# A change to a kernel

A Trainium2 kernel in raw Bass. Each change is traced through the code before it is run; then its result is given, and at the end why.

## The inputs

From the reference program:

~~~python
D_MODEL = 1024
BATCH = 1
SEQ = 256
DEPTH = 2
DEC_BATCH = 8
DEC_SEQ = 8
PAST_LEN = 2048
PAGE_SIZE = 128
N_EVEN = (DEPTH + 1) // 2
N_ODD = DEPTH // 2
RET_HEADS = 4
RET_DK = D_MODEL // 8
RET_DV = D_MODEL // 8
ML_HEADS = 4
ML_DK = D_MODEL // 8
ML_DV = D_MODEL // 8
ML_CONV = 4
HG_HEADS = 8
HG_DK = D_MODEL // 8
HG_DV = D_MODEL // 8
D_FF = 2816
N_EXPERTS = 8
TOP_K = 2
D_FF_EXPERT = 2816
RET_CHUNK = 128
ML_CHUNK = 128
HG_CHUNK = 16
ROPE_BASE = 10000.0
EPS = 1e-6
FORGET_BIAS_LO = 3.0
FORGET_BIAS_HI = 6.0
RET_W = RET_HEADS * RET_DV
ML_W = ML_HEADS * ML_DV
HG_W = HG_HEADS * HG_DV
AB_SPLITS = (RET_HEADS * RET_DK, RET_HEADS * RET_DK, RET_W, RET_W,
             ML_HEADS * ML_DK, ML_HEADS * ML_DK, ML_W, ML_W, ML_HEADS, ML_HEADS)
AB_IN = sum(AB_SPLITS)
C_SPLITS = (HG_HEADS * HG_DK, HG_HEADS * HG_DK, HG_W, HG_W)
C_IN = sum(C_SPLITS)
kernel_name = 'hybrid_retnet_mlstm_hgrn2_moe_step'
~~~

The reference program's inputs, by name, type and shape:

~~~text
x_prompt: float32 [1, 256, 1024]
x_sample: float32 [8, 8, 1024]
state_ret: float32 [1, 8, 4, 128, 128]
state_mlstm_c: float32 [1, 8, 4, 128, 128]
state_mlstm_n: float32 [1, 8, 4, 128]
state_mlstm_m: float32 [1, 8, 4]
state_conv: float32 [1, 8, 3, 1024]
state_hgrn: float32 [1, 8, 8, 128, 128]
ln_mix: float32 [2, 1024]
ln_ffn: float32 [2, 1024]
ln_final: float32 [1024]
w_in_ab: float32 [1, 1024, 4104]
b_gates_ab: float32 [1, 8]
conv_w_ab: float32 [1, 4, 1024]
conv_b_ab: float32 [1, 1024]
ret_gn: float32 [1, 512]
ml_gn: float32 [1, 512]
w_out_ab: float32 [1, 1024, 1024]
w_in_c: float32 [1, 1024, 4096]
hg_lower: float32 [2, 1024]
hg_gn: float32 [1, 1024]
w_out_c: float32 [1, 1024, 1024]
w_ffn_gate: float32 [1, 1024, 2816]
w_ffn_up: float32 [1, 1024, 2816]
w_ffn_down: float32 [1, 2816, 1024]
w_router: float32 [1, 1024, 8]
b_router: float32 [1, 8]
w_moe_gate: float32 [1, 8, 1024, 2816]
w_moe_up: float32 [1, 8, 1024, 2816]
w_moe_down: float32 [1, 8, 2816, 1024]
~~~

## The kernel

This version passes the check below. Parts that the changes do not touch are left out, as marked.

~~~python
import math
from contextlib import ExitStack
import numpy as np
import concourse.bass as bass
from concourse import mybir
F32 = mybir.dt.float32
I32 = mybir.dt.int32
F32R = mybir.dt.float32r
ALU = mybir.AluOpType
ACT = mybir.ActivationFunctionType
AX = mybir.AxisListType
P = 128
D = 1024
KD = D // P
TP = 256
NB, TS = 8, 8
SMP = NB * TS
NT = TP + SMP
BLK = [(0, 128), (128, 128), (256, 64)]
H4 = 4
HG = 8
DH = 128
# ... lines 23 to 31 left out
FC = 256
NFC = FF // FC
UNIT = 2048
DSTAGE = 2
DSPLIT = 2
NST = 3
CH = 512
NCH = 6
CHW = [CH] * 5 + [FC]
# ... lines 41 to 50 left out
GROUP = {"rq": 0, "rk": 1, "rv": 2, "rg": 3, "mq": 4, "mk": 5, "mv": 6, "mo": 7}
AB_STEPS = [(w.rstrip("0123456789"), int("0" + w.lstrip("abcdefghijklmnopqrstuvwxyz_"))) for w in """
# ... lines 53 to 65 left out
    mo2 state5 score6 finish5
    mo3 shift7 weigh6
    rg0 state6 score7 finish6 center0 center1
# ... lines 69 to 74 stand in the diff
for _name, _width in (("ident", P), ("ones", P), ("inv_d", P), ("eps", 1), ("pick", 16), ("center", P),
                      ("cos", NT), ("sin", NT), ("decay", H4 * 320), ("qdec", H4 * SMP), ("kdec", 3 * H4),
                      ("mmask", 192), ("reset", NT), ("minrow", NT), ("level", 7 * P),
# ... lines 78 to 89 left out
def constants():
# ... lines 91 to 103 left out
    half = DH // 2
# ... lines 105 to 133 left out
    put("reset", np.tile(np.where(start, 0.0, 1.0), (P, 1)))
    put("minrow", np.tile(np.where(start, -3e38, 3e38), (P, 1)))
    level = np.zeros((P, 7, P))
# ... lines 137 to 148 left out
def trunk_kernel(nc, A, O):
    with ExitStack() as ctx:
        def sb(name, shape, dt=F32):
            return ctx.enter_context(nc.sbuf_tensor(name, shape, dt))
        sems = {}
        def S(name):
            if name not in sems:
                sems[name] = ctx.enter_context(nc.semaphore(name))
            return sems[name]
        banks = [ctx.enter_context(nc.psum_tensor(f"bank{i}", [P, 512], F32)) for i in range(8)]
        base = -(-nc.sbuf_base // 32) * 32
        RING = (DSTAGE + 2 * DSPLIT) * UNIT
        ring = sb("ring", [P, RING])
        hT = sb("hT", [P, KD, NT])
        arena = sb("arena", [P, 26880])
        AT_RING, AT_HT, AT_ARENA = 0, RING, RING + KD * NT
        def parts(name, at, *shape):
            assert at % 8 == 0
            return nc.alloc_sbuf_tensor_at(name, [P, *shape], F32R, offset=base + 4 * at)
# ... lines 168 to 176 left out
        def C(name, rows=P):
            a, w = CONST[name]
            return cst[0:rows, a:a + w]
        def prow(name, k):
            return prm[:, PRM[name] + k:PRM[name] + k + 1]
        ident = C("ident")
# ... lines 183 to 185 left out
        def region(at, *shape):
            n = math.prod(shape)
            v = arena[:, at:at + n]
            if len(shape) == 1:
                return v
            if len(shape) == 2:
                return v.rearrange("p (a b) -> p a b", b=shape[1])
            return v.rearrange("p (a b c) -> p a b c", b=shape[1], c=shape[2])
# ... lines 194 to 199 stand in the diff
        VX = region(14592, NB // 2, DH)
        XC = region(15616, 4, XW)
        CV = region(17004, 2, CW)
# ... lines 203 to 205 left out
        EM = region(25072, 2, NT)
        ROW = region(25712, 3, NT)
        SQH = {"hn0": [region(15616 + NT * u if u < 6 else 20480 + NT * (u - 6), NT) for u in range(KD)],
# ... lines 209 to 217 stand in the diff
        NN = region(4224, P)
        CT = region(20256, KD, 27)
        CO = arena[0:27, 16480:16480 + D]
        CARRY = region(26672, KD, 24)
        FTH, FTL = parts("ff_hi", AT_ARENA, FT, NT), parts("ff_lo", AT_ARENA + FT * NT, FT, NT)
        NSG = 4
        SG = region(14080, NSG, NT)
# ... lines 225 to 232 stand in the diff
        AN, SL = region(6144, CH), region(6656, CH)
        AT_AT = {c: 2 * CH if c == NCH - 1 else CH * (c % 2) for c in range(NCH)}
        ATH, ATL = parts("at_hi", AT_ARENA + 7680, 2 * CH + FC), parts("at_lo", AT_ARENA + 8960, 2 * CH + FC)
# ... lines 236 to 262 left out
        step = -1
# ... lines 264 to 271 left out
        LB = small[:, 128:136]
        OMLB = small[:, 136:144]
        LBT = small[:, 144:168].rearrange("p (a b) -> p a b", b=8)
        QE = small[:, 168:296].rearrange("p (a b) -> p a b", b=SMP)
# ... lines 276 to 281 left out
        ES = C("decay")[:, 0:HG * SMP].rearrange("p (h n) -> p h n", n=SMP)
# ... lines 283 to 315 left out
        w_oc = A["w_out_c"][0].rearrange("(k p) n -> p k n", p=P)
        w_fg = A["w_ffn_gate"][0].rearrange("(k p) n -> p k n", p=P)
        w_fu = A["w_ffn_up"][0].rearrange("(k p) n -> p k n", p=P)
# ... lines 319 to 325 stand in the diff
        NDENSE = len(plan)
        place = {key: n for n, key in enumerate(plan)}
        dense_landed = [S(f"dense_landed_{s}") for s in range(DSTAGE)]
# ... lines 329 to 345 left out
        def after_fill(eng, name):
            kind, n = ticket[name]
            eng.wait_ge(filled[kind], n + 1)
        def after_empty(eng, name):
            kind, n = ticket[name]
            eng.wait_ge(emptied[kind], n + 1)
        def halves(X, j):
            m = 1 << j
            if j >= 3:
                w = X[:, :, 0:TP]
                if j == 7:
                    return w[:, :, 0:P], w[:, :, P:TP], w[:, :, P - 1:P]
                w = w.rearrange("p h (n m) -> p h n m", m=2 * m)
                return w[:, :, :, 0:m], w[:, :, :, m:2 * m], w[:, :, :, m - 1:m]
            w = X.rearrange("p h (n m) -> p (h n) m", m=2 * m)
            return w[:, :, 0:m], w[:, :, m:2 * m], w[:, :, m - 1:m]
        block = ctx.enter_context(nc.Block())
        @block.tensor
        def _(pe):
            mm = nc.tensor.matmul
            def open_bank(kind, ahead=0):
                n = count[kind] + ahead
                if n >= 4:
                    pe.wait_ge(emptied[kind], n - 3)
                return bank_of(kind, n)
            def close_bank(kind, ins, name):
                assert name not in ticket
                ticket[name] = (kind, count[kind])
                count[kind] += 1
                ins.then_inc(filled[kind], 1)
            def need_unit(*key):
                n = place[key]
                pe.wait_ge(S("dense_split"), n + 1)
                return unit_view(n, DWH), unit_view(n, DWL)
            def used_unit(key, kind, name):
                unit_read[place[key]] = (filled[kind], ticket[name][1] + 1)
# ... lines 382 to 385 left out
            def gemm_tile(w, cols, src, kind, name, ks, ready=None):
                b = open_bank(kind)
                for k in range(ks):
                    if ready is not None:
                        pe.wait_ge(S(ready), k + 1)
                    ins = product3(b[:, 0:NT], [x[:, k, cols:cols + P] for x in w], [x[:, k, :] for x in src],
                                   k == 0, k == ks - 1)
                close_bank(kind, ins, name)
            def token_tiles(w, src, key, tag):
                for i, (t0, tn) in enumerate(BLK):
                    b = open_bank("dve")
                    for k in range(KD):
                        ins = product3(b[0:tn, 0:256], [x[:, k, t0:t0 + tn] for x in src], [x[:, k, :] for x in w],
                                       k == 0, k == KD - 1)
                    close_bank("dve", ins, (tag, key[2], i))
                used_unit(key, "dve", (tag, key[2], 2))
# ... lines 402 to 405 left out
            def group_tiles(src, c, ready):
                for half in range(2):
                    key = ("ab", c, half)
# ... lines 409 to 424 left out
            def group_tokens(src, c, tag):
                for half in range(2):
                    key = ("ab", c, half)
# ... lines 428 to 455 left out
            def head_scales(tag):
                b = open_bank("act")
                for u in range(KD):
                    if tag == "hn0":
                        after_empty(pe, ("cen", u))
                    else:
                        pe.wait_ge(S("hn1_squares"), u + 1)
# ... lines 463 to 505 left out
            def weigh(b, left, probs, right, states):
# ... lines 507 to 511 left out
                for s in range(NB):
                    ins = mm(b[:, TP + s * TS:TP + (s + 1) * TS], states[:, s, :], right[:, s * TS:(s + 1) * TS],
                             start=False, stop=(s == NB - 1), skip_group_check=True)
                return ins
# ... lines 516 to 522 stand in the diff
                close_bank("dve", ins, ("num", layer, u))
                if layer == 0 and u >= H4:
                    b = open_bank("dve")
                    pe.wait_ge(S("qn"), u - H4 + 1)
                    ins = weigh(b, lambda i: ones[0:BLK[i][1], :], probs, WPS[:, u % 2, :], None)
                    close_bank("dve", ins, ("den", u))
            def state(layer, u):
# ... lines 530 to 540 left out
                pe.wait_ge(S(f"vx{layer}"), u + 1)
# ... lines 542 to 579 left out
            for name, u in AB_STEPS:
# ... lines 581 to 584 left out
                elif name in ("mq", "mk", "mo", "rg"):
                    key = ("ab", GROUP[name], u // 2)
# ... lines 587 to 589 left out
                elif name == "mv":
                    key = ("ab", GROUP[name], u)
                    token_tiles(need_unit(*key), HA, key, ("V", 0, 1))
# ... lines 593 to 630 left out
            for f in range(FT):
                key = ("ffn", f // 2, f % 2)
# ... lines 633 to 636 left out
            for m in range(KD):
                b = open_bank("dve")
                for half in range(2):
# ... lines 640 to 646 left out
                    if half == 0:
                        ins.then_inc(S("fd_half_used"), 1)
                        unit_read[place[("fd", m, 0)]] = (S("fd_half_used"), m + 1)
                close_bank("dve", ins, ("fd", m))
# ... lines 651 to 660 stand in the diff
                            at = slice(i * P, (i + 1) * P)
                            ins = mm(b[:, (2 * j + i) * P:(2 * j + i + 1) * P], K[:, h + j, at], Q[:, h + j, at],
# ... lines 663 to 722 stand in the diff
            pe.wait_ge(S("router_in"), 32)
            b = open_bank("act")
# ... lines 725 to 752 left out
            def spread():
                for g in range(2):
                    for m in range(4):
                        at = slice((4 * g + m) * P, (4 * g + m + 1) * P)
# ... lines 757 to 762 left out
            with pe.Fori(0, rounds) as it:
                def gate_up(c, q):
# ... lines 765 to 772 left out
                    ks = UNIT // n
                    for j in range(ks):
                        k = ks * q + j
                        for h in range(n // 512):
                            at = slice(h * 512, (h + 1) * 512)
# ... lines 778 to 780 left out
                def turn(c):
# ... lines 782 to 785 left out
                def down(c, r):
# ... lines 787 to 793 left out
                    for j in range(2):
                        ff = slice(AT_AT[c] + (2 * r + j) * P, AT_AT[c] + (2 * r + j + 1) * P)
                        for g in range(2):
                            at = slice(g * 512, (g + 1) * 512)
# ... lines 798 to 820 left out
        def _(sp):
# ... lines 822 to 825 left out
            def load_dense(n):
                if n >= DSTAGE:
                    sp.wait_ge(S("dense_split"), n - DSTAGE + 1)
                key, c, half = plan[n]
                v = unit_view(n, DST)
                sem = dense_landed[n % DSTAGE]
                if key == "ffn":
                    at = slice(c * FC + half * P, c * FC + half * P + P)
# ... lines 834 to 919 left out
        def _(act):
            tick = {"n": 0}
            act_step = S("act_step")
            def step(ins):
                tick["n"] += 1
                ins.then_inc(act_step, 1)
                return tick["n"]
            def take(name):
                after_fill(act, name)
                kind, n = ticket[name]
                assert kind == "act"
                return bank_of("act", n)
            def free(ins):
                ins.then_inc(emptied["act"], 1)
# ... lines 934 to 944 left out
            def split_dense():
                n = next(split, None)
                if n is None:
                    return
                act.wait_ge(dense_landed[n % DSTAGE], 32 * (n // DSTAGE + 1))
                if n >= DSPLIT:
                    act.wait_ge(*unit_read[n - DSPLIT])
                fn(unit_flat(n, DWH), unit_flat(n, DST), ACT.Copy).then_inc(S("dense_hi"), 1)
# ... lines 953 to 1032 left out
            def prompt_state(layer, u):
                b = take(("sp", layer, u))
                if u + 8 * layer >= 2:
                    act.wait_ge(S(f"sp_stored_{u % 2}"), 16 * ((u + 8 * layer) // 2))
                ins = fn(SPO[:, u % 2, :], b[:, 0:DH], ACT.Copy)
                if layer == 0 and u >= H4:
                    ins = fn(NRAW[:, u - H4, :], b[:, DH:DH + 9], ACT.Copy)
                free(ins)
                out = O["hg_p"] if layer else O["ret_p"] if u < H4 else O["mc_p"]
                after_empty(act, ("sp", layer, u))
                act.dma_start(out[0, 0, u if layer else u % H4], SPO[:, u % 2, :]).then_inc(S(f"sp_stored_{u % 2}"), 16)
# ... lines 1044 to 1122 left out
            for f in range(FT + 1):
# ... lines 1124 to 1128 left out
                if f > 0:
                    after_empty(act, ("fu", f - 1))
                    fn(FTH[:, f - 1, :], SG[:, (f - 1) % NSG, :], ACT.Copy).then_inc(S("ff_hi"), 1)
                if f < FT:
                    split_dense()
            for k in range(KD):
                split_dense()
                split_dense()
                squares("n2", lambda k: after_empty(act, ("fd", k)), (k,))
            act.wait_ge(S("lb_max"), 1)
# ... lines 1139 to 1176 stand in the diff
            root("n3")
            act.wait_ge(S("router_in"), 32)
            free(fn(LGT, take("logit_rows")[0:NE, 0:NT], ACT.Identity, bias=brt[:, 0:1]))
# ... lines 1180 to 1184 left out
            def split_high(done, p, k):
# ... lines 1186 to 1188 left out
                fn(WH[SLOT_OF[p]][:, :], STAGE[:, s, :], ACT.Copy).then_inc(S("unit_hi"), 1)
            def tokens_high(k):
                for g in range(2):
                    act.wait_ge(S("xg_full"), k + g + 1)
                    hi = XGH[:, 4 * g:4 * g + 4, :].rearrange("p k n -> p (k n)")
                    fn(hi, banks[g][:, :], ACT.Copy).then_inc(S("xg_high"), 1)
# ... lines 1195 to 1197 left out
            fn(GATE[:, :, :], GATE[:, :, :], ACT.Exp).then_inc(S("router_exp"), 1)
# ... lines 1199 to 1201 left out
            with act.Fori(0, rounds) as it:
                def silu(c):
# ... lines 1204 to 1207 left out
                    fn(SL[:, 0:n], banks[2 * (c % 2)][:, 0:n], ACT.Silu).then_inc(S("silu_done"), 1)
                def turned(c):
                    act.wait_ge(S("t_full"), it * NCH + c + 1)
                    n = CHW[c]
                    fn(ATH[:, AT_AT[c]:AT_AT[c] + n], banks[6 + c % 2][:, 0:n], ACT.Copy).then_inc(S("at_hi"), 1)
# ... lines 1213 to 1234 left out
            fn(SS[:, 0:1], C("eps"), ACT.Sqrt).then_inc(S("first_written"), 1)
            for i, (t0, tn) in enumerate(BLK):
# ... lines 1237 to 1239 left out
                fn(SS[0:tn, i:i + 1], SS[0:tn, i:i + 1], ACT.Sqrt, scale=1.0 / D, bias=C("eps", tn)).then_inc(
# ... lines 1241 to 1245 left out
        def _(dve):
# ... lines 1247 to 1249 left out
            def step(ins):
                tick["n"] += 1
                ins.then_inc(dve_step, 1)
                dve.wait_ge(dve_step, tick["n"])
            def take(name):
                after_fill(dve, name)
                kind, n = ticket[name]
                assert kind == "dve"
                return bank_of("dve", n)
            def free(ins):
                ins.then_inc(emptied["dve"], 1)
            split = iter(range(NDENSE))
            def split_dense():
                n = next(split, None)
                if n is None:
                    return
                dve.wait_ge(S("dense_hi"), n + 1)
                v.tensor_tensor(unit_flat(n, DWL), unit_flat(n, DST), unit_flat(n, DWH).bitcast(F32),
                                ALU.subtract).then_inc(S("dense_split"), 1)
# ... lines 1269 to 1309 left out
                    free(v.tensor_copy(V[0:tn, i, 512 * c:512 * (c + 1)], take((("V", 0, c), i))[0:tn, :]))
            def values(layer, c, half):
                at = 512 * c + 256 * half
                for i, (t0, tn) in enumerate(BLK):
                    free(v.tensor_copy(V[0:tn, i, at:at + 256], take((("V", layer, c), half, i))[0:tn, 0:256]))
# ... lines 1315 to 1320 left out
                step(v.tensor_tensor_scan(B_R, C("reset", H4), Z_R, 0.0, ALU.mult, ALU.add))
# ... lines 1322 to 1359 left out
            def new_states(layer, u, scale):
                slot = ST[:, u % NST]
                for g in range(2):
                    b = take(("ss", layer, u, g))
                    for s in range(4):
                        q = 4 * g + s
                        ins = v.scalar_tensor_tensor(out=slot[:, q, :], in0=slot[:, q, :], scalar=scale(q),
                                                     in1=b[:, s * DH:(s + 1) * DH], op0=ALU.mult, op1=ALU.add)
                    free(ins)
# ... lines 1369 to 1498 left out
            for f in range(FT + 1):
# ... lines 1500 to 1503 left out
                if f == FT // 2:
                    for i in range(NST):
                        dve.wait_ge(S(f"state_out_{i}"), 16 * len(range(i, KD, NST)))
                if f > 0:
                    dve.wait_ge(S("ff_hi"), f)
                    v.tensor_tensor(FTL[:, f - 1, :], SG[:, (f - 1) % NSG, :], FTH[:, f - 1, :].bitcast(F32),
                                    ALU.subtract).then_inc(S("ff_ready"), 1)
# ... lines 1511 to 1519 left out
            v.tensor_tensor(LBT[:, 1, :], bound[:, 1, :], LBT[:, 2, :], ALU.subtract).then_inc(S("lb_max"), 1)
# ... lines 1521 to 1523 left out
            step(v.tensor_tensor(LB, LBT[:, 1, :], LBT[:, 2, :], ALU.mult))
            step(v.tensor_scalar(OMLB, LB, -1.0, 1.0, ALU.mult, ALU.add))
# ... lines 1526 to 1625 stand in the diff
            projected_out("oc")
            normed("n3", "ln_ffn", 8, hT)
# ... lines 1628 to 1645 left out
            v.tensor_tensor(GATE[:, :, :], LG[:, :, :], V1[:, :].unsqueeze(2).to_broadcast([P, 3, NE]),
                            ALU.subtract).then_inc(S("router_diff"), 1)
# ... lines 1648 to 1664 left out
            v.tensor_scalar(IDX[:, :, :], ROW_OF[:, :, :], -1.0, None, ALU.add).then_inc(S("rows_known"), 1)
# ... lines 1666 to 1670 left out
            v.tensor_scalar(NIT[0:1, 0:1], RND[0:1, 3:4], float(NE), None, ALU.add).then_inc(S("rounds_known"), 1)
            def split_low(hi, p):
                s, w = STAGE_OF[p], SLOT_OF[p]
                dve.wait_ge(S("unit_hi"), hi)
                v.tensor_tensor(WL[w][:, :], STAGE[:, s, :], WH[w][:, :].bitcast(F32), ALU.subtract).then_inc(
                    S("unit_split"), 1)
            def tokens_low(k):
                for g in range(2):
                    dve.wait_ge(S("xg_high"), k + g + 1)
                    hi, lo = [X[:, 4 * g:4 * g + 4, :].rearrange("p k n -> p (k n)") for X in (XGH, XGL)]
                    v.tensor_tensor(lo, banks[g][:, :], hi.bitcast(F32), ALU.subtract).then_inc(S("xg_low"), 1)
# ... lines 1682 to 1695 left out
            with dve.Fori(0, rounds) as it:
# ... lines 1697 to 1703 left out
                def turned(c):
                    dve.wait_ge(S("at_hi"), it * NCH + c + 1)
                    at = slice(AT_AT[c], AT_AT[c] + CHW[c])
# ... lines 1707 to 1718 left out
            for i, (t0, tn) in enumerate(BLK):
                dve.wait_ge(S(f"second_in_{i}"), 16)
                dve.wait_ge(S("x_rows"), i + 1)
                for g in range(2):
                    at = slice(g * 512, (g + 1) * 512)
# ... lines 1724 to 1742 left out
        def _(pool):
# ... lines 1744 to 1754 left out
            def load_state(layer, u):
                pool.dma_start(ST[:, u % NST], src_of(layer, u).rearrange("b k v -> k b v")).then_inc(
                    S(f"state_in_{layer}_{u % NST}"), 16)
            def store_state(layer, u):
                after_empty(pool, ("ss", layer, u, 1))
                pool.dma_start(dst_of(layer, u).rearrange("b k v -> k b v"), ST[:, u % NST]).then_inc(
                    S(f"state_out_{u % NST}"), 16)
            def spread(layer, u):
                if u >= 1:
                    after_fill(pool, ("ss", layer, u - 1, 1))
                v1 = V[0:SMP, 2, u * DH:(u + 1) * DH].unsqueeze(1).to_broadcast([SMP, NB // 2, DH])
                m = C("hmask", SMP).unsqueeze(2).to_broadcast([SMP, NB // 2, DH])
                g.tensor_tensor(VX[0:SMP], v1, m, ALU.mult).then_inc(S(f"vx{layer}"), 1)
# ... lines 1768 to 1777 left out
            stored = [0] * NST
# ... lines 1779 to 1784 left out
            for name, u in AB_STEPS:
                if name in ("mq", "mk"):
                    conv_tail(4 * (GROUP[name] - 4) + u)
                elif name == "silu" and u >= 4:
                    pool.wait_ge(S("conv_silu"), u + 1)
                    g.tensor_scalar(K[:, u, :], K[:, u, :], DH ** -0.5, None, ALU.mult).then_inc(S("keys_scaled"), 1)
                elif name == "weigh":
# ... lines 1792 to 1796 left out
                    if 1 <= u <= KD - NST:
                        pool.wait_ge(S(f"state_out_{(u - 1) % NST}"), 16 * stored[(u - 1) % NST])
                        load_state(0, u - 1 + NST)
                    spread(0, u)
# ... lines 1801 to 1824 stand in the diff
                after_empty(pool, ("hn", i, 1))
                for j in range(2):
# ... lines 1827 to 1836 left out
            for s in range(NST):
                pool.wait_ge(S(f"state_out_{s}"), 16 * stored[s])
# ... lines 1839 to 1855 left out
    ins = {name[3:]: nc.dram_tensor(name, a.shape, F32, kind="ExternalInput").ap() for name, a in arrays.items()}
# ... lines 1857 to 1860 left out
~~~

## The check

Each version is built for the chip and then run in the instruction-level simulator with its race detector on. The run must end, and the outputs must be finite and agree with the reference within bounds. A version can fail by a data race, a semaphore race, a deadlock, NaN or inf, wrong values, a read of memory that it has not written, or a refusal by the build. The simulator fills memory that was never written with NaN and refuses most reads of bytes that still belong to an earlier tile.

## Change 1, to the kernel above

~~~diff
--- before.py
+++ after.py
@@ -69,6 +69,29 @@
     rg1 weigh7 center2 center3 gate0 gate1
     rg2 state7 finish7 center4 center5 gate2
     rg3 gate3 center6 n_out center7
+""".split()]
+C_GROUP = {"f": 2, "q": 0, "g": 6}
+C_STEPS = [(w.rstrip("0123456789"), int("0" + w.lstrip("abcdefghijklmnopqrstuvwxyz_"))) for w in """
+    f0 forget0 f1 forget1 f2 forget2 f3 forget3 ln0
+    q0 scan0 q1 q2 q3
+    f4 la0 f5 la1 f6 la2 f7 la3 sig1
+    q4 forget4 forget5 la4
+    q5 forget6 forget7 ln1 la5
+    q6 scan1 la6
+    q7 la7 silu1
+    v0 la8 end0 lb0 lb1
+    v1 kend0 turn0 lb2 lb3
+    v2 out0 turn1 state0 lb4
+    v3 out1 turn2 state1 lb5
+    g0 out2 lb6
+    g1 turn3 state2 lb7
+    g2 out3 lb8 end1
+    g3 state3 silug0 kend1
+    g4 turn4 gate0
+    g5 out4 turn5 state4 gate1
+    g6 out5 turn6 state5 gate2
+    g7 out6 turn7 state6 gate3 silug1
+    out7 gate4 gate5 gate6 state7 gate7
 """.split()]
 CONST = {}
 _at = 0
@@ -194,6 +217,7 @@
         Q = region(0, KD, NT)
         K = region(2560, KD, NT)
         G = region(5120, KD, NT)
+        GC = region(18176, KD, NT)
         V = region(7680, 3, D)
         ST = region(10752, NST, NB, DH)
         KN = region(13824, 2, 3, DH)
@@ -209,9 +233,9 @@
                "hn1": [region(15616 + NT * u, NT) for u in range(KD)]}
         ROT = region(13824, H4, NT)
         CUM = region(15616, KD, NT)
-        LV = [region(18176, KD, NT), region(20736, KD, NT)]
+        LV = [[region(18176 + (2 * s + i) * 4 * NT, 4, NT) for i in range(2)] for s in range(2)]
         PH = region(23296, HG, 448)
-        OH = region(20736, KD, NT)
+        OH = region(0, KD, NT)
         XN = region(0, 3, D)
         PN = region(3072, P)
         CN = region(3200, D)
@@ -225,8 +249,8 @@
         SQF = {"n1": region(15360, KD, NT), "n2": region(15360, KD, NT),
                "n3": region(7680, KD, NT)}
         HH = parts("h_hi", AT_HT, KD, NT)
-        NX2 = region(10752, KD, NT)
-        HL_A, HL_C, HL_O = parts("h_lo_a", AT_ARENA + 22064, KD, NT), parts("h_lo_c", AT_ARENA + 10752, KD, NT), \
+        NX2 = region(5120, KD, NT)
+        HL_A, HL_C, HL_O = parts("h_lo_a", AT_ARENA + 22064, KD, NT), parts("h_lo_c", AT_ARENA + 5120, KD, NT), \
             parts("h_lo_o", AT_ARENA + 20736, KD, NT)
         HN = region(4096, 3, D)
         XS, YS = region(4096, D), region(5120, D)
@@ -319,7 +343,7 @@
         w_fd = A["w_ffn_down"][0].rearrange("(k p) n -> p k n", p=P)
         AB_ORDER = [0, 1, 2, 4, 5, 6, 7, 3]
         WIDE = (0, 1, 2)
-        C_ORDER = [2, 3, 0, 1, 4, 5, 6, 7]
+        C_ORDER = [2, 0, 3, 1, 4, 5, 6, 7]
         plan = [(kind, c, half) for kind, order in (("ab", AB_ORDER), ("oab", range(2)), ("ffn", range(NFC)),
                                                     ("fd", range(KD)), ("c", C_ORDER), ("oc", range(2)))
                 for c in order for half in range(2)]
@@ -516,7 +540,7 @@
             def outputs(layer, u, probs, probs_ready, right):
                 values = lambda i: V[0:BLK[i][1], i, u * DH:(u + 1) * DH]
                 probs_ready()
-                pe.wait_ge(S(f"qe{layer}"), u + 1)
+                pe.wait_ge(S(f"qe{layer}"), u // 4 + 1 if layer else u + 1)
                 pe.wait_ge(S(f"state_in_{layer}_{u % NST}"), 16 * (u // NST + 1))
                 b = open_bank("dve")
                 ins = weigh(b, values, probs, right, ST[:, u % NST])
@@ -651,10 +675,13 @@
                 used_unit(("fd", m, 1), "dve", ("fd", m))
             rms("n2")
             HC = (HH, HL_C)
-            def same_scores():
-                pe.wait_ge(S("hgrn_k"), HG)
-                after_empty(pe, ("c", 1, 3))
-                for h in range(0, HG, 2):
+            def same_scores(s):
+                pe.wait_ge(S("hgrn_k"), 4 * s + 4)
+                if s == 0:
+                    after_empty(pe, ("c", "q", 3))
+                else:
+                    pe.wait_ge(S("q_silu"), 1)
+                for h in range(4 * s, 4 * s + 4, 2):
                     b = open_bank("dve")
                     for j in range(2):
                         for i in range(2):
@@ -663,60 +690,54 @@
                                      start=True, stop=True)
                     close_bank("dve", ins, ("diag", h))
                 b = open_bank("dve")
-                for h in range(HG):
-                    ins = mm(b[0:SMP, h * SMP:(h + 1) * SMP], K[:, h, TP:NT], Q[:, h, TP:NT], start=True, stop=True)
-                close_bank("dve", ins, ("diag", "s"))
-            def level_scores(j):
-                L = LV[j % 2]
-                pe.wait_ge(S("level_k"), 8 - j)
-                pe.wait_ge(S("level_q"), 8 - j)
+                for h in range(4):
+                    ins = mm(b[0:SMP, h * SMP:(h + 1) * SMP], K[:, 4 * s + h, TP:NT], Q[:, 4 * s + h, TP:NT],
+                             start=True, stop=True)
+                close_bank("dve", ins, ("diag", s, "s"))
+            def level_scores(s, j):
+                L = LV[s][j % 2]
+                pe.wait_ge(S(f"level_mul{s}"), 8 - j)
                 if j == 7:
-                    for g in range(2):
-                        b = open_bank("dve")
-                        for h in range(4):
-                            ins = mm(b[:, h * P:(h + 1) * P], L[:, 4 * g + h, 0:P], L[:, 4 * g + h, P:TP],
-                                     start=True, stop=True)
-                        close_bank("dve", ins, ("lv", j, g))
+                    b = open_bank("dve")
+                    for h in range(4):
+                        ins = mm(b[:, h * P:(h + 1) * P], L[:, h, 0:P], L[:, h, P:TP], start=True, stop=True)
+                    close_bank("dve", ins, ("lv", s, j))
                     return
-                for h in range(0, HG, 2):
+                for h in range(0, 4, 2):
                     b = open_bank("dve")
                     for q in range(2):
                         for i in range(2):
                             at = slice(i * P, (i + 1) * P)
                             ins = mm(b[:, (2 * q + i) * P:(2 * q + i + 1) * P], L[:, h + q, at], L[:, h + q, at],
                                      start=True, stop=True)
-                    close_bank("dve", ins, ("lv", j, h))
+                    close_bank("dve", ins, ("lv", s, j, h) if h == 0 or j < 3 else ("lv", s, j))
                 if j < 3:
                     b = open_bank("dve")
-                    for h in range(HG):
+                    for h in range(4):
                         ins = mm(b[0:SMP, h * SMP:(h + 1) * SMP], L[:, h, TP:NT], L[:, h, TP:NT], start=True, stop=True)
-                    close_bank("dve", ins, ("lv", j, "s"))
-            for c in C_ORDER:
-                for half in range(2):
-                    key = ("c", c, half)
-                    w = need_unit(*key)
-                    if c in (4, 5):
-                        token_tiles(w, HC, key, ("V", 1, c - 4))
+                    close_bank("dve", ins, ("lv", s, j))
+            for name, u in C_STEPS:
+                if name in C_GROUP:
+                    key = ("c", C_GROUP[name] + u // 4, u % 4 // 2)
+                    gemm_tile(need_unit(*key), u % 2 * P, HC, "act", ("c", name, u), KD,
+                              "n2_h" if (name, u) == C_STEPS[0] else None)
+                    if u % 2:
+                        used_unit(key, "act", ("c", name, u))
+                elif name == "v":
+                    key = ("c", 4 + u // 2, u % 2)
+                    token_tiles(need_unit(*key), HC, key, ("V", 1, u // 2))
+                elif name in ("la", "lb"):
+                    if u == 0:
+                        same_scores("ab".index(name[1]))
                     else:
-                        for j in range(2):
-                            first = c == C_ORDER[0] and half == 0 and j == 0
-                            gemm_tile(w, j * P, HC, "act", ("c", c, 2 * half + j), KD, "n2_h" if first else None)
-                        used_unit(key, "act", ("c", c, 2 * half + 1))
-                    if c >= 4:
-                        i = 2 * (c - 4) + half
-                        if i == 0:
-                            same_scores()
-                        else:
-                            level_scores(8 - i)
-            level_scores(0)
-            for u in range(HG + 1):
-                if u > 0:
-                    outputs(1, u - 1, PH[:, u - 1, :], lambda: None, Q[:, u - 1, TP:NT])
-                if u < HG:
-                    pe.wait_ge(S("hgrn_kend"), u + 1)
+                        level_scores("ab".index(name[1]), 8 - u)
+                elif name == "turn":
+                    pe.wait_ge(S("hgrn_kend"), u // 4 + 1)
                     turn_keys(1, u)
-                if u > 0:
-                    state(1, u - 1)
+                elif name == "out":
+                    outputs(1, u, PH[:, u, :], lambda: after_empty(pe, ("lv", u // 4, 0)), Q[:, u, TP:NT])
+                elif name == "state":
+                    state(1, u)
             head_scales("hn1")
             projection_out("oc", (HH, HL_O))
             rms("n3")
@@ -1139,38 +1160,54 @@
             fn(LBT[:, 0:2, :], LBT[:, 0:2, :], ACT.Exp).then_inc(S("lb_exp"), 1)
             root("n2")
             high("n2", NX2)
-            def level_exps(j):
-                act.wait_ge(S("level_diff"), 8 - j)
-                L = LV[j % 2]
+            def level_exps(s, j):
+                act.wait_ge(S(f"level_diff{s}"), 8 - j)
+                L = LV[s][j % 2]
                 cols = slice(0, TP) if j >= 3 else slice(0, NT)
-                fn(L[:, :, cols], L[:, :, cols], ACT.Exp).then_inc(S("level_exp"), 1)
-            for c in C_ORDER:
-                for half in range(2):
-                    for h in (2 * half, 2 * half + 1) if c not in (4, 5) else ():
-                        b = take(("c", c, h))
-                        if c in (2, 3):
-                            free(fn(K[:, 4 * (c - 2) + h, :], b[:, 0:NT], ACT.Sigmoid))
-                        elif c in (0, 1):
-                            free(fn(Q[:, 4 * c + h, :], b[:, 0:NT], ACT.Silu))
-                        else:
-                            free(fn(G[:, 4 * (c - 6) + h, :], b[:, 0:NT], ACT.Silu))
+                fn(L[:, :, cols], L[:, :, cols], ACT.Exp).then_inc(S(f"level_exp{s}"), 1)
+            for name, u in C_STEPS:
+                if name in C_GROUP:
+                    b = take(("c", name, u))
+                    if name == "f":
+                        free(fn(K[:, u, :], b[:, 0:NT], ACT.Sigmoid if u < 4 else ACT.Copy))
+                    elif name == "q":
+                        free(fn(Q[:, u, :], b[:, 0:NT], ACT.Silu if u < 4 else ACT.Copy))
+                    else:
+                        if u == 4:
+                            act.wait_ge(S("hgrn_kend"), 1)
+                        free(fn(GC[:, u, :], b[:, 0:NT], ACT.Copy))
+                    if u % 2:
+                        split_dense()
+                elif name == "v":
                     split_dense()
-                    if c >= 4:
-                        level_exps(7 - (2 * (c - 4) + half))
-                if c == 1:
-                    for h in range(HG):
-                        act.wait_ge(S("forget"), h + 1)
-                        fn(LV[1][:, h, :], LV[1][:, h, :], ACT.Ln).then_inc(S("forget_ln"), 1)
-            act.wait_ge(S("end_diff"), 1)
-            fn(LV[1][:, :, :], LV[1][:, :, :], ACT.Exp).then_inc(S("end_exp"), 1)
-            fn(ES[:, :, :], CUM[:, :, TP:NT], ACT.Exp).then_inc(S("end_exp"), 1)
-            for u in range(HG + 1):
-                if u < HG:
+                elif name == "sig":
+                    after_empty(act, ("c", "f", 7))
+                    fn(K[:, 4:8, :], K[:, 4:8, :], ACT.Sigmoid).then_inc(S("f_sigmoid"), 1)
+                elif name == "ln":
+                    act.wait_ge(S("hgrn_k"), 4 * u + 4)
+                    fn(LV[u][1][:, :, :], LV[u][1][:, :, :], ACT.Ln).then_inc(S("forget_ln"), 1)
+                elif name == "silu":
+                    after_empty(act, ("c", "q", 7))
+                    fn(Q[:, 4:8, :], Q[:, 4:8, :], ACT.Silu).then_inc(S("q_silu"), 1)
+                elif name == "silug":
+                    after_empty(act, ("c", "g", 4 * u + 3))
+                    at = slice(4 * u, 4 * u + 4)
+                    fn(GC[:, at, :], GC[:, at, :], ACT.Silu).then_inc(S("g_silu"), 1)
+                elif name in ("la", "lb"):
+                    if u < 8:
+                        level_exps("ab".index(name[1]), 7 - u)
+                elif name == "end":
+                    act.wait_ge(S("end_diff"), u + 1)
+                    at = slice(4 * u, 4 * u + 4)
+                    fn(LV[u][1][:, :, :], LV[u][1][:, :, :], ACT.Exp).then_inc(S("end_exp"), 1)
+                    fn(ES[:, at, :], CUM[:, at, TP:NT], ACT.Exp).then_inc(S("end_exp"), 1)
+                elif name == "turn":
                     keys(1, u, None)
-                if u > 0:
-                    prompt_state(1, u - 1)
-                    after_empty(act, ("num", 1, u - 1))
-                    fn(SQH["hn1"][u - 1], OH[:, u - 1, :], ACT.Square).then_inc(S("hn1_squares"), 1)
+                elif name == "out":
+                    after_empty(act, ("num", 1, u))
+                    fn(SQH["hn1"][u], OH[:, u, :], ACT.Square).then_inc(S("hn1_squares"), 1)
+                elif name == "state":
+                    prompt_state(1, u)
             head_roots("hn1")
             high("mix1", OH, "hn1")
             projected_out("oc", "n3")
@@ -1526,100 +1563,113 @@
             dve.wait_ge(S("stores"), 16 * 6)
             normed("n2", "ln_mix", 8, NX2, HL_C)
             def forget(h):
-                after_empty(dve, ("c", 2 + h // 4, h % 4))
-                v.tensor_scalar(LV[1][:, h, :], K[:, h, :], OMLB[:, h:h + 1], LB[:, h:h + 1], ALU.mult,
+                s, i = h // 4, h % 4
+                if s == 0:
+                    after_empty(dve, ("c", "f", h))
+                else:
+                    dve.wait_ge(S("f_sigmoid"), 1)
+                v.tensor_scalar(LV[s][1][:, i, :], K[:, h, :], OMLB[:, h:h + 1], LB[:, h:h + 1], ALU.mult,
                                 ALU.add).then_inc(S("forget"), 1)
                 dve.wait_ge(S("forget"), h + 1)
-                v.tensor_scalar(K[:, h, :], LV[1][:, h, :], -1.0, 1.0, ALU.mult, ALU.add).then_inc(S("hgrn_k"), 1)
-            def level_differences(j):
-                L = LV[j % 2]
-                ls, lt, _ = halves(L, j)
-                cs, ct, ref = halves(CUM, j)
+                v.tensor_scalar(K[:, h, :], LV[s][1][:, i, :], -1.0, 1.0, ALU.mult, ALU.add).then_inc(S("hgrn_k"), 1)
+            def of_half(X, s, j):
+                return halves(X[:, 4 * s:4 * s + 4, :], j)
+            def level_differences(s, j):
+                ls, lt, _ = halves(LV[s][j % 2], j)
+                cs, ct, ref = of_half(CUM, s, j)
                 v.tensor_tensor(lt, ct, ref.to_broadcast(list(ct.shape)), ALU.subtract)
-                v.tensor_tensor(ls, ref.to_broadcast(list(cs.shape)), cs, ALU.subtract).then_inc(S("level_diff"), 1)
-            def level_queries(j):
-                L = LV[j % 2]
-                _, lt, _ = halves(L, j)
-                _, qt, _ = halves(Q, j)
-                dve.wait_ge(S("level_exp"), 8 - j)
-                v.tensor_tensor(lt, lt, qt, ALU.mult).then_inc(S("level_q"), 1)
+                v.tensor_tensor(ls, ref.to_broadcast(list(cs.shape)), cs, ALU.subtract).then_inc(S(f"level_diff{s}"), 1)
+            def level_products(s, j):
+                ls, lt, _ = halves(LV[s][j % 2], j)
+                dve.wait_ge(S(f"level_exp{s}"), 8 - j)
+                v.tensor_tensor(lt, lt, of_half(Q, s, j)[1], ALU.mult)
+                v.tensor_tensor(ls, ls, of_half(K, s, j)[0], ALU.mult).then_inc(S(f"level_mul{s}"), 1)
             level = C("level").rearrange("p (j n) -> p j n", n=P)
-            def level_scores(j):
+            def level_scores(s, j):
                 if j == 7:
-                    for g in range(2):
-                        b = take(("lv", j, g))
-                        free(v.tensor_copy(PH[:, 4 * g:4 * g + 4, P:TP], b[:, :].rearrange("p (h n) -> p h n", n=P)))
+                    b = take(("lv", s, j))
+                    free(v.tensor_copy(PH[:, 4 * s:4 * s + 4, P:TP], b[:, :].rearrange("p (h n) -> p h n", n=P)))
                     return
-                for h in range(0, HG, 2):
-                    b = take(("lv", j, h))
+                after_empty(dve, ("lv", s, j + 1) if j < 6 else ("diag", s, "s"))
+                mask = level[:, j, :].bitcast(mybir.dt.uint32).unsqueeze(1).to_broadcast([P, 2, P])
+                for h in range(0, 4, 2):
+                    b = take(("lv", s, j, h) if h == 0 or j < 3 else ("lv", s, j))
                     for q in range(2):
-                        for i in range(2):
-                            at = 0 if i == 0 else TP
-                            ins = v.copy_predicated(PH[:, h + q, at:at + P], level[:, j, :].bitcast(mybir.dt.uint32),
-                                                    b[:, (2 * q + i) * P:(2 * q + i + 1) * P])
+                        both = PH[:, 4 * s + h + q, 0:384].rearrange("p (i n) -> p i n", n=P)[:, 0:3:2, :]
+                        ins = v.copy_predicated(both, mask, b[:, 2 * q * P:2 * (q + 1) * P].rearrange("p (i n) -> p i n", n=P))
                     free(ins)
                 if j < 3:
-                    b = take(("lv", j, "s"))
-                    mask = level[0:SMP, j, 0:SMP].bitcast(mybir.dt.uint32)
-                    for h in range(HG):
-                        ins = v.copy_predicated(PH[0:SMP, h, 384:448], mask, b[0:SMP, h * SMP:(h + 1) * SMP])
+                    b = take(("lv", s, j))
+                    mask = level[0:SMP, j, 0:SMP].bitcast(mybir.dt.uint32).unsqueeze(1).to_broadcast([SMP, 4, SMP])
+                    free(v.copy_predicated(PH[0:SMP, 4 * s:4 * s + 4, 384:448], mask,
+                                           b[0:SMP, 0:4 * SMP].rearrange("p (h n) -> p h n", n=SMP)))
+            def same_scores(s):
+                for h in range(4 * s, 4 * s + 4, 2):
+                    b = take(("diag", h))
+                    for q in range(2):
+                        both = PH[:, h + q, 0:384].rearrange("p (i n) -> p i n", n=P)[:, 0:3:2, :]
+                        ins = v.tensor_tensor(both, b[:, 2 * q * P:2 * (q + 1) * P].rearrange("p (i n) -> p i n", n=P),
+                                              ident.unsqueeze(1).to_broadcast([P, 2, P]), ALU.mult)
                     free(ins)
-            def same_scores():
-                for h in range(0, HG, 2):
-                    b = take(("diag", h))
-                    bv = b[:, :].rearrange("p (h i n) -> p h i n", i=2, n=P)
-                    for q in range(2):
-                        v.tensor_tensor(PH[:, h + q, 0:P], bv[:, q, 0, :], ident, ALU.mult)
-                        ins = v.tensor_tensor(PH[:, h + q, TP:384], bv[:, q, 1, :], ident, ALU.mult)
-                    free(ins)
-                b = take(("diag", "s"))
-                free(v.tensor_tensor(PH[0:SMP, :, 384:448], b[0:SMP, :].rearrange("p (h n) -> p h n", n=SMP),
-                                     ident[0:SMP, 0:SMP].unsqueeze(1).to_broadcast([SMP, HG, SMP]), ALU.mult))
-            for c in C_ORDER:
-                for half in range(2):
-                    if c in (2, 3):
-                        for j in range(2):
-                            forget(4 * (c - 2) + 2 * half + j)
-                    if c in (4, 5):
-                        values(1, c - 4, half)
+                b = take(("diag", s, "s"))
+                free(v.tensor_tensor(PH[0:SMP, 4 * s:4 * s + 4, 384:448],
+                                     b[0:SMP, 0:4 * SMP].rearrange("p (h n) -> p h n", n=SMP),
+                                     ident[0:SMP, 0:SMP].unsqueeze(1).to_broadcast([SMP, 4, SMP]), ALU.mult))
+            for name, u in C_STEPS:
+                if name in C_GROUP:
+                    if u % 2:
+                        split_dense()
+                elif name == "v":
+                    values(1, u // 2, u % 2)
                     split_dense()
-                    if c >= 4:
-                        i = 2 * (c - 4) + half
-                        if i == 0:
-                            after_empty(dve, ("c", 1, 3))
-                        level_queries(7 - i)
-                        if i == 0:
-                            same_scores()
+                elif name == "forget":
+                    forget(u)
+                elif name == "scan":
+                    dve.wait_ge(S("forget_ln"), u + 1)
+                    for h in range(4):
+                        ins = v.tensor_tensor_scan(CUM[:, 4 * u + h, :], C("reset"), LV[u][1][:, h, :], 0.0, ALU.mult, ALU.add)
+                    step(ins)
+                    level_differences(u, 7)
+                elif name in ("la", "lb"):
+                    s = "ab".index(name[1])
+                    if u == 0:
+                        if s == 0:
+                            after_empty(dve, ("c", "q", 3))
                         else:
-                            level_scores(8 - i)
-                        if i < 7:
-                            level_differences(6 - i)
-                if c == 1:
-                    for h in range(HG):
-                        dve.wait_ge(S("forget_ln"), h + 1)
-                        ins = v.tensor_tensor_scan(CUM[:, h, :], C("reset"), LV[1][:, h, :], 0.0, ALU.mult, ALU.add)
-                    step(ins)
-                    level_differences(7)
-            end = LV[1]
-            v.tensor_tensor(end[:, :, 0:TP], CUM[:, :, TP - 1:TP].to_broadcast([P, HG, TP]), CUM[:, :, 0:TP], ALU.subtract)
-            for h in range(HG):
-                cs = CUM[:, h, TP:NT].rearrange("p (b t) -> p b t", t=TS)
-                ins = v.tensor_tensor(end[:, h, TP:NT].rearrange("p (b t) -> p b t", t=TS),
-                                      cs[:, :, TS - 1:TS].to_broadcast([P, NB, TS]), cs, ALU.subtract)
-            ins.then_inc(S("end_diff"), 1)
-            level_scores(0)
-            dve.wait_ge(S("end_exp"), 2)
-            for h in range(HG):
-                v.tensor_tensor(K[:, h, :], K[:, h, :], end[:, h, :], ALU.mult).then_inc(S("hgrn_kend"), 1)
-                v.tensor_tensor(Q[:, h, TP:NT], Q[:, h, TP:NT], ES[:, h, :], ALU.mult).then_inc(S("qe1"), 1)
-            for u in range(HG + 1):
-                if u > 0:
-                    w = u - 1
-                    free(v.tensor_copy(OH[:, w, :], take(("num", 1, w))[:, 0:NT]))
-                    dec = ES[:, w, :].rearrange("p (b t) -> p b t", t=TS)[:, :, TS - 1]
-                    new_states(1, w, lambda q: dec[:, q:q + 1])
-                    dve.wait_ge(S("hn1_squares"), w + 1)
-                    v.scalar_tensor_tensor(out=OH[:, w, :], in0=OH[:, w, :], scalar=prow("hg_gn", w), in1=G[:, w, :],
+                            dve.wait_ge(S("q_silu"), 1)
+                    if u < 8:
+                        level_products(s, 7 - u)
+                    if u < 7:
+                        if u > 0:
+                            after_fill(dve, ("lv", s, 8 - u))
+                        level_differences(s, 6 - u)
+                    if u == 0:
+                        same_scores(s)
+                    else:
+                        level_scores(s, 8 - u)
+                elif name == "end":
+                    at = slice(4 * u, 4 * u + 4)
+                    end = LV[u][1]
+                    v.tensor_tensor(end[:, :, 0:TP], CUM[:, at, TP - 1:TP].to_broadcast([P, 4, TP]), CUM[:, at, 0:TP],
+                                    ALU.subtract)
+                    cs = CUM[:, at, TP:NT].rearrange("p h (b t) -> p h b t", t=TS)
+                    v.tensor_tensor(end[:, :, TP:NT].rearrange("p h (b t) -> p h b t", t=TS),
+                                    cs[:, :, :, TS - 1:TS].to_broadcast([P, 4, NB, TS]), cs,
+                                    ALU.subtract).then_inc(S("end_diff"), 1)
+                elif name == "kend":
+                    at = slice(4 * u, 4 * u + 4)
+                    dve.wait_ge(S("end_exp"), 2 * u + 2)
+                    v.tensor_tensor(K[:, at, :], K[:, at, :], LV[u][1][:, :, :], ALU.mult).then_inc(S("hgrn_kend"), 1)
+                    v.tensor_tensor(Q[:, at, TP:NT], Q[:, at, TP:NT], ES[:, at, :], ALU.mult).then_inc(S("qe1"), 1)
+                elif name == "out":
+                    free(v.tensor_copy(OH[:, u, :], take(("num", 1, u))[:, 0:NT]))
+                elif name == "state":
+                    dec = ES[:, u, :].rearrange("p (b t) -> p b t", t=TS)[:, :, TS - 1]
+                    new_states(1, u, lambda q: dec[:, q:q + 1])
+                elif name == "gate":
+                    dve.wait_ge(S("hn1_squares"), u + 1)
+                    dve.wait_ge(S("g_silu"), u // 4 + 1)
+                    v.scalar_tensor_tensor(out=OH[:, u, :], in0=OH[:, u, :], scalar=prow("hg_gn", u), in1=GC[:, u, :],
                                            op0=ALU.mult, op1=ALU.mult).then_inc(S("gated1"), 1)
             dve.wait_ge(S("gated1"), HG)
             mix(OH, "hn1", lambda u: None, HL_O)
@@ -1801,24 +1851,21 @@
                 elif name == "state":
                     store_state(0, u)
                     stored[u % NST] += 1
-            for j in range(7, -1, -1):
-                pool.wait_ge(S("level_exp"), 8 - j)
-                ls, ks = halves(LV[j % 2], j)[0], halves(K, j)[0]
-                g.tensor_tensor(ls, ls, ks, ALU.mult).then_inc(S("level_k"), 1)
-            after_empty(pool, (("V", 1, 1), 1, 2))
-            after_fill(pool, ("c", 7, 3))
+            after_fill(pool, ("fd", KD - 1))
             for u in range(NST):
                 pool.wait_ge(S(f"state_out_{u}"), 16 * stored[u])
                 load_state(1, u)
-            for u in range(KD + 1):
-                if u < KD:
+            for name, u in C_STEPS:
+                if name == "turn":
+                    if u % 2 == 0:
+                        after_empty(pool, (("V", 1, u // 4), u % 4 // 2, 2))
                     spread(1, u)
-                if u > 0:
-                    store_state(1, u - 1)
-                    stored[(u - 1) % NST] += 1
-                    if u - 1 + NST < KD:
-                        pool.wait_ge(S(f"state_out_{(u - 1) % NST}"), 16 * stored[(u - 1) % NST])
-                        load_state(1, u - 1 + NST)
+                elif name == "out" and 1 <= u <= KD - NST:
+                    pool.wait_ge(S(f"state_out_{(u - 1) % NST}"), 16 * stored[(u - 1) % NST])
+                    load_state(1, u - 1 + NST)
+                elif name == "state":
+                    store_state(1, u)
+                    stored[u % NST] += 1
             pool.wait_ge(S("rows_written"), 16 * NZERO)
             pool.wait_ge(S("rows_known"), 1)
             for i, (t0, tn) in enumerate(BLK):
~~~

### Trace

1. Hunks in order.
- `C_GROUP`, `C_STEPS`: one step list for PE, ACT, DVE and Pool in the C layer.
- `GC` at 18176 to 20736. `LV[s][i]` at 18176 + (2s+i)·1280. `OH` moves to 0 to 2560, which is Q's place. `NX2` and `HL_C` move to 5120 to 7680.
- `C_ORDER` becomes [2,0,3,1,4,...].
- PE: `qe1` is waited per half, `same_scores(s)`, `level_scores(s,j)`, and a step loop.
- ACT: step loop with `f_sigmoid`, `q_silu`, `g_silu`, `level_exp{s}`.
- DVE: `level_products` replaces the Pool key product. Masks are broadcast over two blocks. `end`, `kend` and `gate` become steps.
- Pool: first state loads wait on `("fd", KD - 1)`; spreads, loads and stores follow the steps.

2. Plan against steps. The parse gives ("f",0), ("silug",0) and so on. f0-f3 use group 2, q0-q3 group 0, f4-f7 group 3, q4-q7 group 1, v groups 4 and 5, g groups 6 and 7. This is `C_ORDER`, with half = u % 4 // 2. `split_dense` calls on ACT and DVE: 12 odd tiles plus 4 v steps is 16, as many as the 8·2 before, and each sits after the same unit's last tile. The supply of units does not shift.

3. Does `NX2` at 5120 hit live feed-forward data? `FTH` covers 0 to 7040 and `FTL` 7040 to 14080, both read by the `fd` matmuls. `rms("n2")` is issued on PE after them, and matmuls complete in program order, so the norm root that precedes `normed("n2", ...)` comes after those reads. From then to g7, K ends at 5120 and V starts at 7680; no printed line writes 5120 to 7680.

4. Early state loads: ST is 10752 to 13824, inside `FTL`. `after_fill(pool, ("fd", KD - 1))` is raised by the last fd matmul, so every read of `FTL` is finished. `HL_C` no longer lies there, so the removed wait on `("c",7,3)` is not needed for ST. The removed V wait returns as `after_empty(pool, (("V", 1, u // 4), u % 4 // 2, 2))`, whose name matches `token_tiles`' (tag, key[2], i).

5. Forget path, half 0: ACT sigmoid to K[h], DVE writes `LV[0][1][:, h]`, waits on `forget`, then rewrites K. ACT `ln0` waits `hgrn_k` >= 4, so both readings of LV are over. The scan waits `forget_ln` >= 1; `step(ins)` lets it finish before difference 7 overwrites LV[0][1]. Half 1: copies to K[4:8] are drained by `after_empty(act, ("c", "f", 7))`, sigmoid in place, and DVE waits `f_sigmoid`. DVE later reads K in `level_products`, with no direct wait; `hgrn_k` to `ln` to `forget_ln` supplies it.

6. Level ring, half 0. scan0: diff 7 (count 1). la0: ACT exp 7; DVE product 7 (`level_mul0`=1), diff 6 into LV[0][0], diag. la1: product 6, `after_fill(("lv",0,7))`, diff 5 into LV[0][1], scores 7. The fill proves PE has read level 7. Middle, la4: product 3, fill of level 4, diff 2 into LV[0][0]. la7: product 0, fill of level 1, no diff. la8: scores 0. PE at la u needs `level_mul` >= u, given at la(u-1); ACT needs diff u+1, given there also. No cycle.

7. Can waiting for a fill before freeing starve PE? Levels below 3 fill three dve banks: ("lv",s,j,0), ("lv",s,j,2), ("lv",s,j). Four banks exist, and all earlier ones (V, num, ss) are freed in previous steps of the same list. Three fit. Frees follow PE's close order in every step: diag 0, 2, "s"; then num, then ss.

8. PH writes. `[:, 0:3:2, :]` of three 128-column blocks picks 0:128 and 256:384, matching bank blocks i=0,1. Level 7 fills 128:256. For j=6 the wait is on ("diag",s,"s"), for j<6 on ("lv",s,j+1), so predicated writes over earlier PH values are ordered by completion. The sample part pairs [64,4,64] shapes on all three operands. Each has at most one PSUM input, and SBUF operands start at partition 0. The new sample operands of `end` have three free dims, the rank already used for `halves` with j from 3 to 6.

9. V before PE reads it. out0 waits `("lv",0,0)` emptied; v0 precedes la8, which covers columns 0:256. Question: out2 reads columns 256:384, written at v1, after that ticket. PE passed lb3 earlier, waiting `level_mul1` >= 3, which DVE raises in lb2, after `values(1,0,1)` on its strict FIFO with that increment at completion. So v1's columns are in place for out2 and out3. out4 waits `("lv",1,0)`, later than v3.

10. end/kend. end0 overwrites LV[0][1] after DVE took level 0, which PE filled after level 1. ACT exponentiates after `end_diff` 1, giving `end_exp` 2, and kend0 waits 2; end1 gives 4 and kend1 waits 4. Q and K of half 0 have no PE score readers left by then. turn0..3 need `hgrn_kend` 1 and turn4 needs 2, raised at g3 before g4's turn4.

11. GC over LV[0]. GC[0..3] sits on LV[0][0]; g0's fill follows PE's level 0 matmuls. GC[4..7] sits on LV[0][1], read last by kend0's K product; `act.wait_ge(S("hgrn_kend"), 1)` at u == 4 closes it. silug waits for its four copies, and gates wait `g_silu` u//4+1.

12. OH over Q. OH[u] is written after `take(("num",1,u))`, so PE's read of Q[:,u,TP:NT] is over. Half 1's level products use Q[4:8], while OH reaches u=4 only at g5, after lb8 and kend1. `SQH["hn1"][u]` overlays CUM[u]: out0 follows end0, and out4 (g5) follows end1 (g2), and ACT's own ES reads are covered through `end_exp`, which DVE waits for in kend before it frees `("num", 1, u)` for ACT. `HL_O` overlays LV[1], read last by kend1.

13. spread(1,u) at turn u waits on ss u-1, a later step for PE except at u = 4, where state3 comes before turn4. From Pool, PE state u-1 needs only `vx1` >= u, already raised, so pool is released. State u-1 is stored before out u in the list for u=1..5, so loads 3 to 7 reuse drained slots; PE out3 at g2 finds the load issued at out1. The body of `keys` is left out, but turn u still comes after state u-2, as before.

14. Semaphores: four names go and nine come. The Trainium skill gives 256 per core; the full total cannot be formed from printed lines, but growth is five.

15. Weighing: no fault was found. The riskiest new access is GC[4..7] over LV[0][1], closed by `act.wait_ge(S("hgrn_kend"), 1)`; next is the V read at out2, closed by the `level_mul1` chain. Left-out helpers (`keys`, `mix`, `high`) carry the remaining risk. The forecast is that the version passes.

Verdict before the run: it passes the check (chance of passing: 83 in 100).

### Result

The version passed the check. It also gave the right result on a Trainium2 chip.

## Why change 1 passed

A near version failed with a data race:

~~~text
RaceCondition: Single-core race (core 0)
WRITE(arena) without proper synchronization with prior op READ(arena) which is DVE instruction #440, but this WRITE is only synchronized with DVE instructions through #439.
Prior Instruction I-8599 : DVE TensorScalarPtr wait:S[forget]>=4 out=[dt.float32@arena_set+3520:[[26880, 128], [1, 320]]] in=[dt.float32@arena_set+20416:[[26880, 128], [1, 320]], -1, 1] op0=AluOpType.mult reverse0=False op1=AluOpType.add reverse1=False apply_transpose=False is_tensor_scalar_addr=False is_scalar_tensor_tensor=False is_tensor_tensor_scan=False negate_second_output=False  update:S[hgrn_k]++1
[cut]
~~~

From that version to this one:

~~~diff
--- before.py
+++ after.py
@@ -1185,5 +1185,5 @@
                     fn(K[:, 4:8, :], K[:, 4:8, :], ACT.Sigmoid).then_inc(S("f_sigmoid"), 1)
                 elif name == "ln":
-                    act.wait_ge(S("forget"), 4 * u + 4)
+                    act.wait_ge(S("hgrn_k"), 4 * u + 4)
                     fn(LV[u][1][:, :, :], LV[u][1][:, :, :], ACT.Ln).then_inc(S("forget_ln"), 1)
                 elif name == "silu":
@@ -1591,4 +1591,5 @@
                     free(v.tensor_copy(PH[:, 4 * s:4 * s + 4, P:TP], b[:, :].rearrange("p (h n) -> p h n", n=P)))
                     return
+                after_empty(dve, ("lv", s, j + 1) if j < 6 else ("diag", s, "s"))
                 mask = level[:, j, :].bitcast(mybir.dt.uint32).unsqueeze(1).to_broadcast([P, 2, P])
                 for h in range(0, 4, 2):
~~~

The tightest place is the in-place `Ln`. In `forget`, DVE writes `LV[s][1][:, i, :]`, raises `forget`, then reads those columns back to make K and raises `hgrn_k`. ACT's `ln` step overwrites those columns. The passing version has ACT wait with `act.wait_ge(S("hgrn_k"), 4 * u + 4)`, so the fourth head's read is complete first.

The near version waited on `forget` instead, which the first of the two instructions raises. Its message fits: DVE #440 waits `S[forget]>=4`, reads arena+20416 and writes arena+3520. With `LV[0][1]` at 18176 + 1280 = 19456, head 3 starts at 19456 + 960 = 20416; K's head 3 is at 2560 + 960 = 3520. "Only synchronized with DVE instructions through #439" is the instruction that raised `forget` to 4. The message does not name the write; it is likely ACT's `Ln`. The rule comes from the message and the code: a wait orders only what had finished when its semaphore rose, and a write needs the last reader ordered too. Half 1 has the same shape with counts of 8; its race was not run. The other added line, `after_empty(dve, ...)` in `level_scores`, orders writes to PH, which starts at 23296, so it does not bear on a read at arena+20416.

The trace in hindsight. The forecast was right. Step 5 decided it: "ACT `ln0` waits `hgrn_k` >= 4, so both readings of LV are over", exactly the near version's fault, though "both readings" miscounts: the first instruction writes LV and only the second reads it. The weighing put the GC overlay first instead; that wait is real. Step 6 is false in "la7: product 0, fill of level 1, no diff": `after_fill` stands under `if u < 7`, so it runs for u = 1 to 6 only, and at la7 the fill is awaited by `take` inside `level_scores(s, 1)`. The ring still holds, as no difference is written there. Step 2 is false for the v steps in "with half = u % 4 // 2": their key is `("c", 4 + u // 2, u % 2)`, which still follows `C_ORDER`. Its other counts recount correctly, as do the 16 splits and the semaphore growth of nine less four. The pass settles the doubt about left-out `keys`, `mix` and `high` for this run.

To carry over. When one engine overwrites a buffer in place that another engine writes and then reads back, check that the wait covers the last read, not only the write before it.
